# Transformer block: gated mixing with memory attention, projection, gated feed-forward, normalisations

A Trainium2 kernel in Tile, and a series of changes to it. Each change is traced through the code, then its result is given.

The first part walks over four chunks of 512 tokens: `v_half` builds the gating values, `scores`, `turn` and `read` attend to the memory, `mixed` and `gate` mix, and `project` adds the residual. The second part runs three passes over the tokens, with `up` forming the gated product by seven block products and `down` accumulating into the residual tiles. Outside `mixed`, `gating_constants`, the normalisations and the transposes, every fp32 operand is split into a high and a low float32r part, and three TensorE passes per product sum them in PSUM. ScalarE and VectorE evacuate PSUM, GpSimd, with VectorE beside it in the last pass, adds up the rows for the normalisations, and the DRAM tile `x1d` carries the result of the first part to the second. Data dependencies and slot waits are tracked for every tile, and `in_order` chains the TensorE instructions in the order of the code.

## The inputs

The reference program's inputs, by name, type and shape:

~~~text
x: float32 [1, 2048, 1024]
mem: float32 [1, 256, 1024]
a_w_in: float32 [1, 1024, 2304]
a_v_ln_g: float32 [1, 1024]
a_v_ln_b: float32 [1, 1024]
a_w_s: float32 [1, 8, 128, 128]
a_b_s: float32 [1, 8, 128]
b_w_in: float32 [0, 1024, 1536]
b_sinks: float32 [0, 16]
rel_bias: float32 [32, 16]
c_w_in: float32 [0, 1024, 2304]
c_conv_w: float32 [0, 31, 1024]
c_conv_b: float32 [0, 1024]
c_ln_g: float32 [0, 1024]
c_ln_b: float32 [0, 1024]
d_w_in: float32 [0, 1024, 3328]
d_conv_w: float32 [0, 3, 1024]
w_mem_kv: float32 [1, 1024, 512]
w_o: float32 [1, 1280, 1024]
ln1_g: float32 [1, 1024]
ln1_b: float32 [1, 1024]
ffn_w_in: float32 [1, 1024, 5632]
ffn_w_down: float32 [1, 2816, 1024]
ln2_g: float32 [1, 1024]
ln2_b: float32 [1, 1024]
~~~

## The kernel

This version passes the check below.

~~~python
import math
from contextlib import ExitStack
import numpy as np
import concourse.bass as bass
import concourse.tile as tile
from concourse import mybir
from concourse.masks import make_identity
from concourse._compat import with_exitstack
F32 = mybir.dt.float32
F32R = mybir.dt.float32r
AF = mybir.ActivationFunctionType
ALU = mybir.AluOpType
AX = mybir.AxisListType
P = 128
D = 1024
SEQ = 2048
MEM = 256
MIX = 1024
HEADS = 4
HD = 64
GROUPS = 8
DFF = 2816
KD = D // P
KB = (MIX + HEADS * HD) // P
NF = DFF // P
TC = 512
NCHUNK = SEQ // TC
FPASSES = (688, 680, 680)
FBLOCKS = (4, 4, 4, 4, 3, 3)
ALPHA = 2.0 ** 0.25
EPS = 1e-5
@with_exitstack
def trunk_kernel(ctx, tc, xT, memT, wv, wuq, ws, bs, vg, vb, wmk, wmv, wo,
                 ln1g, ln1b, w1, w2, ln2g, ln2b, outT):
    nc = tc.nc
    PSUM = bass.MemoryType.PSUM
    common = ctx.enter_context(tc.tile_pool(name="common", bufs=1))
    psum = ctx.enter_context(tc.tile_pool(name="psum", bufs=3, space=PSUM))
    dram = ctx.enter_context(tc.tile_pool(name="dram", bufs=1, space=bass.MemoryType.DRAM))
    last_on_pe = []
    def in_order(ins):
        if last_on_pe:
            tc.add_manual_dep(ins.ins, last_on_pe.pop().name,
                              mybir.DependencyInfo(mybir.DependencyClass.NoSync, mybir.DependencyReason.DATA),
                              reason="order of TensorE")
        last_on_pe.append(ins.ins)
    def matmul(*args, **kw):
        in_order(nc.tensor.matmul(*args, **kw))
    def transpose(*args):
        in_order(nc.tensor.transpose(*args))
    def ps(name):
        return psum.tile([P, 2, 512], F32, tag="ps", name=name)
    def ps1(name):
        return psum.tile([P, 512], F32, tag="ps1", bufs=2, name=name)
    def raw(shape, name):
        return common.tile(shape, F32, tag="raw", bufs=3, name=name)
    def split(hi, lo, src):
        nc.scalar.copy(hi, src)
        nc.vector.tensor_sub(lo, src, hi.bitcast(F32))
    def load_split(t, src, shape, name, pieces=1):
        r = raw([P, *shape], f"r_{name}")
        n = shape[0] // pieces
        for i in range(pieces):
            s = slice(i * n, (i + 1) * n)
            nc.sync.dma_start(out=r[:, s], in_=src[:, s])
            split(t[:, 0, s], t[:, 1, s], r[:, s])
    PASSES = ((0, 0), (0, 1), (1, 0))
    ident = common.tile([P, P], F32, tag="ident", name="ident")
    make_identity(nc, ident)
    ones = common.tile([P, P], F32, tag="ones", name="ones")
    nc.vector.memset(ones, 1.0)
    cols = {}
    for nm, src in (("vg", vg), ("vb", vb), ("l1g", ln1g), ("l1b", ln1b), ("l2g", ln2g), ("l2b", ln2b)):
        t = common.tile([P, KD], F32, tag=nm, name=nm)
        nc.gpsimd.dma_start(out=t, in_=src)
        cols[nm] = t
    x1d = dram.tile([D, SEQ], F32, tag="x1d", name="x1d")
    class Norm:
        def __init__(self, g, b, n, name, engines=(nc.gpsimd,)):
            self.g, self.b, self.n, self.name = cols[g], cols[b], n, name
            self.engines = engines
            self.ys, self.s, self.s2 = [], [], []
        def tile(self, tag, bufs):
            return common.tile([P, 512], F32, tag=tag, bufs=bufs, name=f"{tag}_{self.name}")[:, 0:self.n]
        def add(self, y, m0):
            for j in range(y.shape[1]):
                m, ne = m0 + j, len(self.engines)
                self.ys.append((y[:, j], m))
                if m < 2 * ne and m >= ne:
                    self.s.append(self.tile("s1", 2))
                    self.engines[m - ne].tensor_add(self.s[-1], self.ys[m - ne][0], y[:, j])
                elif m >= 2 * ne:
                    self.engines[m % ne].tensor_add(self.s[m % ne], self.s[m % ne], y[:, j])
        def centre(self):
            mp, ne = ps1(f"mean_{self.name}")[:, 0:self.n], len(self.engines)
            for i, s in enumerate(self.s):
                matmul(mp, ones, s, start=i == 0, stop=i == ne - 1)
            for y, m in self.ys:
                nc.vector.scalar_tensor_tensor(out=y, in0=mp, scalar=-1.0 / D, in1=y, op0=ALU.mult, op1=ALU.add)
                if m < ne:
                    self.s2.append(self.tile("s2", 2))
                    nc.scalar.activation(self.s2[m], y, AF.Square)
                else:
                    sq = self.tile("sq", 2)
                    nc.scalar.activation(sq, y, AF.Square)
                    self.engines[m % ne].tensor_add(self.s2[m % ne], self.s2[m % ne], sq)
        def scale(self, store):
            n, ne = self.n, len(self.engines)
            nb = next(b for b in range(1, n) if n % b == 0 and n <= b * P)
            q = n // nb
            vp = ps1(f"var_{self.name}")
            for j in range(nb):
                for i, s2 in enumerate(self.s2):
                    matmul(vp[0:q, j:j + 1], s2[:, j * q:(j + 1) * q], ones[:, 0:1],
                                     start=i == 0, stop=i == ne - 1)
            v, r, t = (common.tile([P, 4], F32, tag=f"ln_{x}", bufs=2, name=f"{x}_{self.name}")[0:q, 0:nb]
                       for x in "vrt")
            nc.vector.tensor_scalar(v, vp[0:q, 0:nb], 1.0 / D, EPS, ALU.mult, ALU.add)
            inv_sqrt(r, v, t)
            dg = common.tile([P, 4 * P], F32, tag="dg", name=f"dg_{self.name}")[0:q, 0:n]
            nc.vector.tensor_tensor(out=dg.rearrange("p (b t) -> p b t", b=nb),
                                    in0=ident[0:q, 0:q].unsqueeze(1).broadcast_to([q, nb, q]),
                                    in1=r.unsqueeze(2).broadcast_to([q, nb, q]), op=ALU.mult)
            rp = ps1(f"rstd_{self.name}")[:, 0:n]
            matmul(rp, ones[0:q, :], dg, start=True, stop=True)
            for y, m in self.ys:
                nc.vector.tensor_mul(y, y, rp)
                nc.scalar.activation(y, y, AF.Identity, scale=self.g[:, m:m + 1], bias=self.b[:, m:m + 1])
                store(y, m)
    def inv_sqrt(r, v, t):
        nc.scalar.activation(r, v, AF.Sqrt)
        nc.vector.reciprocal(r, r)
        nc.vector.tensor_mul(t, r, r)
        nc.vector.tensor_mul(t, t, v)
        nc.vector.tensor_scalar(t, t, -0.5, 1.5, ALU.mult, ALU.add)
        nc.vector.tensor_mul(r, r, t)
    with tc.tile_pool(name="rows", bufs=4, reuse_waits="tile") as yp_, \
            tc.tile_pool(name="mixer", bufs=1, reuse_waits="tile") as mx:
        kT = mx.tile([P, 2, 2, MEM], F32R, name="kT")
        vz = mx.tile([P, 2, 2, HEADS, P], F32R, name="vz")
        wm = mx.tile([P, GROUPS, P], F32, name="wm")
        bt = mx.tile([P, GROUPS, P], F32, name="bt")
        def wsp(shape, name):
            return mx.tile(shape, F32R, tag="wsp", bufs=3, name=name)
        def xs(shape, name):
            return mx.tile(shape, F32R, tag="xs", bufs=8, name=name)
        def gt(shape, name):
            return mx.tile(shape, F32R, tag="gt", bufs=5, name=name)
        def acc(shape, name):
            return yp_.tile(shape, F32, tag="acc", name=name)
        def load_weight(src, shape, name, pieces=1):
            w = wsp([P, 2, *shape], f"w_{name}")
            load_split(w, src, shape, name, pieces)
            return w
        def gating_constants():
            nc.gpsimd.dma_start(out=wm, in_=ws)
            nc.vector.memset(wm[64:128, :, 0:64], 0.0)
            bsb = acc([P, GROUPS, P], "bsb")
            nc.gpsimd.dma_start(out=bsb, in_=bs.broadcast_to([P, GROUPS, P]))
            rp = ps("rowsum")
            for h in range(2):
                matmul(rp[:, h, :], ones, wm[:, 4 * h:4 * h + 4, :], start=True, stop=True)
            for g in range(GROUPS):
                nc.vector.scalar_tensor_tensor(
                    out=bt[:, g, :], in0=rp[:, g // 4, (g % 4) * P:(g % 4 + 1) * P],
                    scalar=cols["vb"][:, g:g + 1], in1=bsb[:, g, :], op0=ALU.mult, op1=ALU.add)
        def memory_kv():
            mt = []
            for j in range(2):
                r = raw([P, 4, MEM], f"r_mem{j}")
                nc.sync.dma_start(out=r, in_=memT[:, 4 * j:4 * j + 4, :])
                t = xs([P, 2, 4, MEM], f"mem{j}")
                split(t[:, 0], t[:, 1], r)
                mt.append(t)
            kp = ps("kp")
            for m in range(2):
                w = load_weight(wmk[m], [KD, P], f"mk{m}")
                for k in range(KD):
                    for i, (a, b) in enumerate(PASSES):
                        matmul(kp[:, m, 0:MEM], w[:, a, k, :], mt[k // 4][:, b, k % 4, :],
                                         start=k == 0 and i == 0, stop=k == KD - 1 and i == 2)
            split(kT[:, 0], kT[:, 1], kp[:, :, 0:MEM])
            vp = ps("vp")
            for j in range(2):
                w = load_weight(wmv[:, 4 * j:4 * j + 4, :], [4, HEADS * HD], f"mv{j}")
                for k in range(4):
                    for c in range(2):
                        for i, (a, b) in enumerate(PASSES):
                            matmul(vp[:, c, 0:MEM], mt[j][:, a, k, c * P:(c + 1) * P], w[:, b, k, :],
                                             start=j == 0 and k == 0 and i == 0,
                                             stop=j == 1 and k == 3 and i == 2)
            nc.vector.memset(vz.bitcast(F32), 0.0)
            for par in range(2):
                for c in range(2):
                    src = vp[:, c, 0:MEM].rearrange("p (q r d) -> p q r d", r=2, d=HD)[:, :, par, :]
                    hi = vz[:, 0, c].rearrange("p (q r) x -> p q r x", r=2)[:, :, par, par * HD:(par + 1) * HD]
                    lo = vz[:, 1, c].rearrange("p (q r) x -> p q r x", r=2)[:, :, par, par * HD:(par + 1) * HD]
                    split(hi, lo, src)
        class Chunk:
            def __init__(self, c):
                self.c, self.t0 = c, c * TC
                self.xc = []
            def load_x(self, j):
                t = xs([P, 2, 2, TC], f"x{self.c}_{j}")
                load_split(t, xT[:, 2 * j:2 * j + 2, self.t0:self.t0 + TC], [2, TC], f"x{self.c}_{j}",
                           2 if self.c == j == 0 else 1)
                self.xc.append(t)
            def v_half(self, hooks):
                c = self.c
                self.z = z = [mx.tile([P, MIX], F32, tag="z", bufs=4, name=f"z{c}_{b}")
                              for b in range(4)]
                st = common.tile([P, 4, 2, 6], F32, tag="bst", name=f"bst{c}")
                mv = common.tile([P, 4, 2], F32, tag="mv", name=f"mv{c}")
                rs = common.tile([P, 4], F32, tag="rs", name=f"rs{c}")
                rt = common.tile([P, 4], F32, tag="rt", name=f"rt{c}")
                for h in range(2):
                    vps = [ps(f"v{c}_{h}_{i}") for i in range(2)]
                    for j in range(4):
                        if h == 0:
                            self.load_x(j)
                        first = c == h == j == 0
                        w = load_weight(wv[:, 2 * j:2 * j + 2, h * 512:(h + 1) * 512], [2, 512], f"v{c}_{h}_{j}",
                                        2 if first else 1)
                        order = [(b, k) for b in range(4) for k in range(2)]
                        for b, k in sorted(order, key=lambda x: x[1]) if first else order:
                            if True:
                                for i, (pa, pb) in enumerate(PASSES):
                                    matmul(vps[b // 2][:, b % 2, :],
                                                     self.xc[j][:, pa, k, b * P:(b + 1) * P], w[:, pb, k, :],
                                                     start=j == 0 and k == 0 and i == 0,
                                                     stop=j == 3 and k == 1 and i == 2)
                        if (h, j) in hooks:
                            hooks[h, j]()
                    for b in range(4):
                        zz = z[b][:, h * 512:(h + 1) * 512]
                        nc.scalar.activation(zz, vps[b // 2][:, b % 2, :], AF.Gelu_apprx_tanh)
                        nc.vector.bn_stats(st[:, b, h, :], zz)
                for b in range(4):
                    nc.vector.bn_aggr(mv[:, b, :], st[:, b])
                nc.vector.tensor_scalar(mv[:, :, 1], mv[:, :, 1], EPS, None, ALU.add)
                inv_sqrt(rs, mv[:, :, 1], rt)
                for b in range(4):
                    nc.vector.tensor_scalar(z[b], z[b], mv[:, b, 0:1], rs[:, b:b + 1], ALU.subtract, ALU.mult)
            def feature_major(self, p, tiles, name):
                for m, src in enumerate(tiles):
                    w = load_weight(src, [KD, P], f"{name}_{m}")
                    for k in range(KD):
                        for i, (a, b) in enumerate(PASSES):
                            matmul(p[:, m, :], w[:, a, k, :], self.xc[k // 2][:, b, k % 2, :],
                                             start=k == 0 and i == 0, stop=k == KD - 1 and i == 2)
            def queries(self):
                c = self.c
                qp = ps(f"q{c}")
                self.feature_major(qp, [wuq[8], wuq[9]], f"q{c}")
                self.q = xs([P, 2, 2, TC], f"qs{c}")
                split(self.q[:, 0], self.q[:, 1], qp)
                self.br = [gt([P, 2, 2, TC], f"br{c}_{j}") for j in range(5)]
                self.pT, self.pr = {}, {}
            def scores(self, b):
                c, q = self.c, self.q
                sp = ps(f"sc{c}_{b}")
                sv = sp.rearrange("p a (b m) -> p (a b) m", m=MEM)
                for h in range(HEADS):
                    rows = slice((h % 2) * HD, (h % 2 + 1) * HD)
                    for i, (pa, pb) in enumerate(PASSES):
                        matmul(sv[:, 2 * (h % 2) + h // 2, :], q[rows, pa, h // 2, b * P:(b + 1) * P],
                                         kT[rows, pb, h // 2, :], start=i == 0, stop=i == 2)
                mxv = common.tile([P, HEADS], F32, tag="mxv", bufs=2, name=f"mx{c}_{b}")
                sm = common.tile([P, HEADS], F32, tag="sm", bufs=2, name=f"sm{c}_{b}")
                nc.vector.reduce_max(mxv, sv, axis=AX.X)
                nc.vector.tensor_scalar(mxv, mxv, -(HD ** -0.5), None, ALU.mult)
                pr = self.pr[b] = acc([P, HEADS, MEM], f"p{c}_{b}")
                for h in range(HEADS):
                    nc.scalar.activation(pr[:, h, :], sv[:, h, :], AF.Exp, scale=HD ** -0.5,
                                         bias=mxv[:, h:h + 1], accum_out=sm[:, h:h + 1])
                nc.vector.reciprocal(sm, sm)
                nc.vector.tensor_tensor(out=pr, in0=pr, in1=sm.unsqueeze(2).broadcast_to([P, HEADS, MEM]),
                                        op=ALU.mult)
            def turn(self, b):
                c, pr = self.c, self.pr[b]
                hf, tt = divmod(b, 2)
                if tt == 0:
                    self.pT[hf] = [xs([P, 2, 2, 2, 256], f"pT{c}_{hf}_{i}") for i in range(2)]
                tp = ps(f"tp{c}_{b}")
                tv = tp.rearrange("p a (b m) -> p (a b) m", m=P)
                for h in range(HEADS):
                    for mc in range(2):
                        transpose(tv[:, 2 * h + mc, :],
                                            pr[:, 2 * (h % 2) + h // 2, mc * P:(mc + 1) * P], ident)
                for i in range(2):
                    hi, lo = (self.pT[hf][i][:, x].rearrange("p a b t -> p (a b) t")[:, :, tt * P:(tt + 1) * P]
                              for x in range(2))
                    split(hi, lo, tv[:, 4 * i:4 * i + 4, :])
            def read(self, hf):
                op = ps1(f"o{self.c}_{hf}").rearrange("p (i t) -> p i t", i=2)
                for i in range(2):
                    n = 0
                    for hh in range(2):
                        for mc in range(2):
                            for pa, pb in PASSES:
                                matmul(op[:, i, :], vz[:, pa, mc, 2 * i + hh, :],
                                                 self.pT[hf][i][:, pb, hh, mc, :], start=n == 0, stop=n == 11)
                                n += 1
                split(self.br[4][:, 0, :, hf * 256:(hf + 1) * 256], self.br[4][:, 1, :, hf * 256:(hf + 1) * 256], op)
            def mixed(self, j):
                c = self.c
                sp = ps(f"sg{c}_{j}")
                for m in range(2):
                    g = 2 * j + m
                    for b in range(4):
                        matmul(sp[:, m, b * P:(b + 1) * P], self.z[b][:, g * P:(g + 1) * P], wm[:, g, :],
                                         start=True, stop=True)
                self.t = acc([P, 2, TC], f"ta{c}_{j}")
                for m in range(2):
                    g = 2 * j + m
                    nc.vector.scalar_tensor_tensor(
                        out=self.t[:, m, :].rearrange("p (b i) -> p b i", i=P),
                        in0=sp[:, m, :].rearrange("p (b i) -> p b i", i=P), scalar=cols["vg"][:, g:g + 1],
                        in1=bt[:, g:g + 1, :].broadcast_to([P, 4, P]), op0=ALU.mult, op1=ALU.add)
            def gate(self, j):
                c = self.c
                up = ps(f"u{c}_{j}")
                self.feature_major(up, [wuq[2 * j], wuq[2 * j + 1]], f"u{c}_{j}")
                u = acc([P, 2, TC], f"ua{c}_{j}")
                nc.scalar.activation(u, up, AF.Gelu_apprx_tanh)
                nc.vector.tensor_mul(u, u, self.t)
                split(self.br[j][:, 0], self.br[j][:, 1], u)
            def project(self):
                c = self.c
                self.norm = Norm("l1g", "l1b", TC, f"a{c}")
                halves = ((8, 9, 0, 1, 2), (3, 4, 5, 6, 7))
                for j in range(4):
                    yp = ps(f"y{c}_{j}")
                    for m in range(2):
                        for part, ks in enumerate(halves):
                            w = load_weight(wo[2 * j + m, :, 5 * part:5 * part + 5, :], [5, P], f"o{c}_{j}_{m}_{part}")
                            for n, k in enumerate(ks):
                                for i, (a, b) in enumerate(PASSES):
                                    matmul(yp[:, m, :], w[:, a, n, :], self.br[k // 2][:, b, k % 2, :],
                                                     start=part == 0 and n == 0 and i == 0,
                                                     stop=part == 1 and n == 4 and i == 2)
                    y = acc([P, 2, TC], f"ya{c}_{j}")
                    for x in range(2):
                        nc.vector.scalar_tensor_tensor(out=y, in0=self.xc[j][:, x].bitcast(F32), scalar=ALPHA,
                                                       in1=(yp, y)[x], op0=ALU.mult, op1=ALU.add)
                    self.norm.add(y, 2 * j)
            def store(self, y, m):
                nc.sync.dma_start(out=x1d[m * P:(m + 1) * P, self.t0:self.t0 + TC], in_=y)
        late = None
        for c in range(NCHUNK):
            ch = Chunk(c)
            hooks = {}
            if late is not None:
                hooks = {(0, 1): late.norm.centre, (1, 0): lambda l=late: l.norm.scale(l.store)}
            ch.v_half(hooks)
            if c == 0:
                memory_kv()
                gating_constants()
            ch.queries()
            ch.mixed(0)
            ch.gate(0)
            ch.scores(0)
            ch.scores(1)
            ch.mixed(1)
            ch.gate(1)
            ch.turn(0)
            ch.turn(1)
            ch.scores(2)
            ch.scores(3)
            ch.mixed(2)
            ch.gate(2)
            ch.read(0)
            ch.turn(2)
            ch.turn(3)
            ch.mixed(3)
            ch.gate(3)
            ch.read(1)
            ch.project()
            late = ch
    with tc.tile_pool(name="sums", bufs=KD, reuse_waits="tile") as fa, \
            tc.tile_pool(name="ffn", bufs=1, reuse_waits="tile") as ff:
        class Pass:
            def __init__(self, no):
                self.no, self.t0, self.n = no, sum(FPASSES[:no]), FPASSES[no]
                self.h = self.n // 2
                self.x = {p: [] for p in range(1, 8)}
                self.ya = []
            def load(self, ks):
                no, n, h = self.no, self.n, self.h
                for k in ks:
                    r = [raw([P, n], f"r_f{no}_{k}_{i}") for i in range(2)]
                    for i in range(2):
                        k0 = (k + 4 * i) * P
                        nc.sync.dma_start(out=r[i], in_=x1d[k0:k0 + P, self.t0:self.t0 + n])
                    b11, b12, b21, b22 = r[0][:, 0:h], r[0][:, h:n], r[1][:, 0:h], r[1][:, h:n]
                    t1, t2, t3, t4 = (ff.tile([P, h], F32, tag="tmp", bufs=8, name=f"t{i}_{no}_{k}")
                                      for i in range(1, 5))
                    nc.vector.tensor_sub(t1, b12, b11)
                    nc.vector.tensor_sub(t2, b22, t1)
                    nc.gpsimd.tensor_sub(t3, b22, b12)
                    nc.vector.tensor_sub(t4, b21, t2)
                    for p, src in ((1, b11), (6, t2), (2, b21), (7, t3), (5, t1), (4, t4), (3, b22)):
                        t = ff.tile([P, 2, h], F32R, tag="xs", bufs=28, name=f"x{no}_{k}_{p}")
                        split(t[:, 0], t[:, 1], src)
                        self.x[p].append(t)
            def up(self, f):
                no, h = self.no, self.h
                ra, rb = (raw([P, KD, P], f"r_u{no}_{f}_{i}") for i in range(2))
                for i, r in enumerate((ra, rb)):
                    nc.sync.dma_start(out=r, in_=w1[i * NF + f])
                a11, a12, a21, a22 = ra[:, 0:4], ra[:, 4:8], rb[:, 0:4], rb[:, 4:8]
                s1, s2, s3, s4 = (ff.tile([P, 4, P], F32, tag="sums", bufs=4, name=f"s{i}_{no}_{f}")
                                  for i in range(1, 5))
                nc.gpsimd.tensor_add(s1, a21, a22)
                nc.gpsimd.tensor_sub(s2, s1, a11)
                nc.gpsimd.tensor_sub(s3, a11, a21)
                nc.gpsimd.tensor_sub(s4, a12, s2)
                pa, pb = ps(f"ha{no}_{f}"), ps(f"hb{no}_{f}")
                a0, a1, b0, b1 = (p[:, i, 0:h] for p in (pa, pb) for i in range(2))
                def product(no_, src, out, start, stop):
                    w = ff.tile([P, 2, 4, P], F32R, tag="wsp", bufs=7, name=f"w{no_}_{no}_{f}")
                    split(w[:, 0], w[:, 1], src)
                    for k in range(4):
                        for i, (a, b) in enumerate(PASSES):
                            matmul(out, w[:, a, k, :], self.x[no_][k][:, b],
                                             start=start and k == 0 and i == 0, stop=stop and k == 3 and i == 2,
                                             skip_group_check=True)
                def tmp(name):
                    return ff.tile([P, h], F32, tag="tmp", bufs=8, name=f"{name}_{no}_{f}")
                m1, u2, u3, c12, c21, c22 = (tmp(x) for x in ("m1", "u2", "u3", "c12", "c21", "c22"))
                product(1, a11, a0, True, False)
                nc.scalar.copy(m1, a0)
                product(6, s2, a1, True, True)
                nc.vector.tensor_add(u2, a1, m1)
                product(2, a12, a0, False, True)
                nc.scalar.activation(m1, a0, AF.Silu)
                product(7, s3, b0, True, False)
                nc.vector.tensor_add(u3, b0, u2)
                product(5, s1, b1, True, False)
                nc.vector.tensor_add(c22, b1, u3)
                product(4, a22, b0, False, True)
                nc.vector.tensor_add(c21, b0, u2)
                product(3, s4, b1, False, True)
                nc.vector.tensor_add(c12, b1, u2)
                nc.scalar.activation(c12, c12, AF.Silu)
                g = ff.tile([P, 2, self.n], F32R, tag="gt", bufs=5, name=f"g{no}_{f}")
                for i, (x, y) in enumerate(((m1, c21), (c12, c22))):
                    nc.vector.tensor_mul(y, y, x)
                    split(g[:, 0, i * h:(i + 1) * h], g[:, 1, i * h:(i + 1) * h], y)
                return g
            def residual(self):
                for m in range(KD):
                    y = fa.tile([P, self.n], F32, tag="acc", name=f"fa{self.no}_{m}")
                    nc.sync.dma_start(out=y, in_=x1d[m * P:(m + 1) * P, self.t0:self.t0 + self.n])
                    self.ya.append(y)
            def down(self, blk, gs, f0, cut, done):
                no, nb = self.no, len(gs)
                for ci, ranges in enumerate(cut):
                    for m in range(KD):
                        w = ff.tile([P, 2, nb, P], F32R, tag="wsp", bufs=7, name=f"wd{no}_{blk}_{m}_{ci}")
                        load_split(w, w2[m, :, f0:f0 + nb, :], [nb, P], f"d{no}_{blk}_{m}_{ci}")
                        p = ps(f"d{no}_{blk}_{m}_{ci}")
                        for k in range(nb):
                            for i, (a, b) in enumerate(PASSES):
                                for n, (ta, tb) in enumerate(ranges):
                                    matmul(p[:, n, 0:tb - ta], w[:, a, k, :], gs[k][:, b, ta:tb],
                                                     start=k == 0 and i == 0, stop=k == nb - 1 and i == 2)
                        ta, tb, n = ranges[0][0], ranges[-1][1], len(ranges)
                        y = self.ya[m][:, ta:tb].rearrange("p (n t) -> p n t", n=n)
                        p = p[:, 0:n, 0:(tb - ta) // n]
                        if blk == 0:
                            nc.vector.scalar_tensor_tensor(out=y, in0=y, scalar=ALPHA, in1=p,
                                                           op0=ALU.mult, op1=ALU.add)
                        else:
                            nc.vector.tensor_add(y, y, p)
                        done(ci, m)
            def norm(self, ta, tb, *engines):
                return Norm("l2g", "l2b", tb - ta, f"b{self.no}_{ta}", *engines)
            def store(self, ta, tb):
                return lambda y, m: nc.sync.dma_start(
                    out=outT[m * P:(m + 1) * P, self.t0 + ta:self.t0 + tb], in_=y)
        hooks = {0: late.norm.centre, 1: lambda l=late: l.norm.scale(l.store)}
        ffn = Pass(0)
        ffn.load(range(4))
        for no in range(len(FPASSES)):
            pa, ffn, h, n = ffn, None, FPASSES[no] // 2, FPASSES[no]
            whole = (((0, h), (h, n)),)
            f0 = 0
            for blk, nb in enumerate(FBLOCKS):
                gs = []
                for f in range(f0, f0 + nb):
                    gs.append(pa.up(f))
                    if f in hooks:
                        hooks.pop(f)()
                end = blk == len(FBLOCKS) - 1
                if blk == 0:
                    pa.residual()
                if not end:
                    pa.down(blk, gs, f0, whole, lambda ci, m: None)
                elif no < len(FPASSES) - 1:
                    ffn = Pass(no + 1)
                    norms = [pa.norm(0, h), pa.norm(h, n)]
                    def done(ci, m):
                        for i in range(2):
                            norms[i].add(pa.ya[m][:, i * h:(i + 1) * h].unsqueeze(1), m)
                        if m % 2:
                            ffn.load([m // 2])
                    pa.down(blk, gs, f0, whole, done)
                    st = [pa.store(0, h), pa.store(h, n)]
                    hooks = {0: norms[0].centre, 1: lambda: (norms[0].scale(st[0]), norms[1].centre()),
                             2: lambda: norms[1].scale(st[1])}
                else:
                    last = (((0, n - 256),), ((n - 256, n),))
                    norms = [pa.norm(*r[0], (nc.vector, nc.gpsimd)) for r in last]
                    def done(ci, m):
                        ta, tb = last[ci][0]
                        norms[ci].add(pa.ya[m][:, ta:tb].unsqueeze(1), m)
                        if ci and m == 2:
                            norms[ci - 1].centre()
                        if ci and m == 6:
                            norms[ci - 1].scale(pa.store(*last[ci - 1][0]))
                    pa.down(blk, gs, f0, last, done)
                    norms[-1].centre()
                    norms[-1].scale(pa.store(*last[-1][0]))
                f0 += nb
def kernel(**inputs):
    import concourse.bacc as bacc
    from concourse.bass_utils import run_bass_kernel_spmd
    f = {k: np.asarray(v) for k, v in inputs.items()}
    def c(a):
        return np.ascontiguousarray(a)
    def stationary(w):
        K, M = w.shape
        return c(w.reshape(K // P, P, M // P, P).transpose(2, 1, 0, 3))
    def rows(w):
        K, N = w.shape
        return c(w.reshape(K // P, P, N).transpose(1, 0, 2))
    def col(v):
        return c(v.reshape(-1, P).T)
    w_in = f["a_w_in"][0]
    w_mem = f["w_mem_kv"][0]
    arrays = {
        "xT": rows(f["x"][0].T),
        "memT": rows(f["mem"][0].T),
        "wv": rows(w_in[:, MIX:2 * MIX]),
        "wuq": stationary(np.concatenate([w_in[:, :MIX], w_in[:, 2 * MIX:]], axis=1)),
        "ws": c(f["a_w_s"][0].transpose(2, 0, 1)),
        "bs": c(f["a_b_s"][0][None]),
        "vg": col(f["a_v_ln_g"][0]),
        "vb": col(f["a_v_ln_b"][0]),
        "wmk": stationary(w_mem[:, :HEADS * HD]),
        "wmv": rows(w_mem[:, HEADS * HD:]),
        "wo": stationary(np.roll(f["w_o"][0], HEADS * HD, axis=0)),
        "ln1g": col(f["ln1_g"][0]),
        "ln1b": col(f["ln1_b"][0]),
        "w1": stationary(f["ffn_w_in"][0]),
        "w2": stationary(f["ffn_w_down"][0]),
        "ln2g": col(f["ln2_g"][0]),
        "ln2b": col(f["ln2_b"][0]),
    }
    nc = bacc.Bacc("TRN2", target_bir_lowering=False, num_devices=1)
    args = [nc.dram_tensor(f"in_{n}", a.shape, mybir.dt.from_np(a.dtype), kind="ExternalInput").ap()
            for n, a in arrays.items()]
    out = nc.dram_tensor("out_T", (D, SEQ), F32, kind="ExternalOutput").ap()
    with tile.TileContext(nc) as tc:
        trunk_kernel(tc, *args, out)
    r = run_bass_kernel_spmd(nc, [{f"in_{n}": a for n, a in arrays.items()}], core_ids=[0])
    return np.ascontiguousarray(r.results[0]["out_T"].T)[None]
~~~

## The check

Each version is built for the chip and then run in the instruction-level simulator with its race detector on. The run must end, and the outputs must be finite and agree with the reference within bounds. A version can fail by a data race (a PSUM bank conflict among them), a semaphore race, a deadlock, NaN or inf, wrong values, a read of memory that it has not written, or a refusal by the build. The simulator fills memory that was never written with NaN and refuses most reads of bytes that still belong to an earlier tile. Tile gives a tile its slot at its first write; tiles of one tag take their slots in the order in which the code first writes them, while other ready work may be reordered; a deadlock over slots is found when the kernel is built.

## Change 1, to the kernel above

~~~diff
--- before.py
+++ after.py
@@ -246,7 +246,7 @@
                     w = load_weight(src, [KD, P], f"{name}_{m}")
                     for k in range(KD):
                         for i, (a, b) in enumerate(PASSES):
-                            matmul(p[:, m, :], w[:, a, k, :], self.xc[k // 2][:, b, k % 2, :],
+                            nc.tensor.matmul(p[:, m, :], w[:, a, k, :], self.xc[k // 2][:, b, k % 2, :],
                                              start=k == 0 and i == 0, stop=k == KD - 1 and i == 2)
             def queries(self):
                 c = self.c
@@ -263,7 +263,7 @@
                 for h in range(HEADS):
                     rows = slice((h % 2) * HD, (h % 2 + 1) * HD)
                     for i, (pa, pb) in enumerate(PASSES):
-                        matmul(sv[:, 2 * (h % 2) + h // 2, :], q[rows, pa, h // 2, b * P:(b + 1) * P],
+                        nc.tensor.matmul(sv[:, 2 * (h % 2) + h // 2, :], q[rows, pa, h // 2, b * P:(b + 1) * P],
                                          kT[rows, pb, h // 2, :], start=i == 0, stop=i == 2)
                 mxv = common.tile([P, HEADS], F32, tag="mxv", bufs=2, name=f"mx{c}_{b}")
                 sm = common.tile([P, HEADS], F32, tag="sm", bufs=2, name=f"sm{c}_{b}")
@@ -285,7 +285,7 @@
                 tv = tp.rearrange("p a (b m) -> p (a b) m", m=P)
                 for h in range(HEADS):
                     for mc in range(2):
-                        transpose(tv[:, 2 * h + mc, :],
+                        nc.tensor.transpose(tv[:, 2 * h + mc, :],
                                             pr[:, 2 * (h % 2) + h // 2, mc * P:(mc + 1) * P], ident)
                 for i in range(2):
                     hi, lo = (self.pT[hf][i][:, x].rearrange("p a b t -> p (a b) t")[:, :, tt * P:(tt + 1) * P]
~~~

The matmuls of `feature_major` and `scores` and the transposes of `turn` are issued directly on `nc.tensor`, outside the chain that `in_order` builds. Two things are to be checked: whether the head groups that share a bank of `sp` each run from start to stop uninterrupted, and whether the three `ps` slots are always freed by work that chained and unchained TensorE instructions can still reach.

`scores` writes head `h` to index `2 * (h % 2) + h // 2` of `sv`, 256 columns each, so heads 0 and 2 share the first bank of `sp`, and heads 1 and 3 the second. A `start` matmul clears the written-bits of its whole bank in the 32-partition quadrants that it writes, as the Trainium skill states under PSUM — Partial Sum Buffer, so head 2 must not start between head 0's three passes. Both write one bank of one tile, and same-bank accesses of a tile keep code order without the chain. `feature_major` has a bank per `m`, and the transposes of `turn` accumulate nothing.

Every `ps` tile is read out inside the function that requests it, and at most two are open at once, against three slots. The other tags also fit in code order: `acc` reaches four of four (two `pr`, `self.t`, `u`) and `xs` seven of eight. First writes of a tag keep code order, and the chain is a subsequence of it. The earliest unissued instruction therefore waits only on issued work.

Verdict: it passes the check.

Result: the version passed the check.

## Change 2, to the kernel above

~~~diff
--- before.py
+++ after.py
@@ -479,7 +479,7 @@
             def store(self, ta, tb):
                 return lambda y, m: nc.sync.dma_start(
                     out=outT[m * P:(m + 1) * P, self.t0 + ta:self.t0 + tb], in_=y)
-        hooks = {0: late.norm.centre, 1: lambda l=late: l.norm.scale(l.store)}
+        hooks = {2: late.norm.centre, 3: lambda l=late: l.norm.scale(l.store)}
         ffn = Pass(0)
         ffn.load(range(4))
         for no in range(len(FPASSES)):
~~~

The last chunk's `late.norm.centre` and `late.norm.scale` now run after `up(2)` and `up(3)` of the first pass instead of after `up(0)` and `up(1)`. Two things are to be checked: whether nothing ordered before the moved `scale` needs the `rows` bytes that `late`'s `acc` tiles hold, and whether every load of `x1d` columns written by `late.store` follows that store.

`FBLOCKS[0]` is 4, so the first block runs `up(0)` to `up(3)`, pops hooks 2 and 3 inside that loop, and calls `pa.residual()` after it. `late`'s four `acc` tiles fill `rows`, 4 × 4096 = 16384 bytes. `sums` opens at the same base with 8 × 2752 = 22016 bytes, so it covers all of `rows`, and `ffn` begins behind it. The `sums` tiles are first written by `residual`, which the code places after `scale`. Before that, `load` and `up` need 28 of 28 `xs` slots, five of eight `tmp` and four of five `gt`, so none of them waits for `scale`.

`late` is chunk 3 and stores columns 1536 to 2047. Pass 0 reads columns 0 to 687 in `load` and `residual`, which chunks 0 and 1 wrote. Pass 1 reads 688 to 1367. Only pass 2, from column 1368 on, meets `late`'s columns, and its `load` is called in the last block of pass 1. `x1d` is a tracked tile, so that load waits for the store.

Verdict: it passes the check.

Result: the version passed the check.

## Change 3, on top of change 2

~~~diff
--- before.py
+++ after.py
@@ -35,7 +35,6 @@
     nc = tc.nc
     PSUM = bass.MemoryType.PSUM
     common = ctx.enter_context(tc.tile_pool(name="common", bufs=1))
-    psum = ctx.enter_context(tc.tile_pool(name="psum", bufs=3, space=PSUM))
     dram = ctx.enter_context(tc.tile_pool(name="dram", bufs=1, space=bass.MemoryType.DRAM))
     last_on_pe = []
     def in_order(ins):
@@ -48,10 +47,11 @@
         in_order(nc.tensor.matmul(*args, **kw))
     def transpose(*args):
         in_order(nc.tensor.transpose(*args))
+    banks = []
     def ps(name):
-        return psum.tile([P, 2, 512], F32, tag="ps", name=name)
+        return banks[-1].tile([P, 2, 512], F32, tag="ps", bufs=3, name=name)
     def ps1(name):
-        return psum.tile([P, 512], F32, tag="ps1", bufs=2, name=name)
+        return banks[-1].tile([P, 512], F32, tag="ps1", bufs=2 if len(banks) == 1 else 8, name=name)
     def raw(shape, name):
         return common.tile(shape, F32, tag="raw", bufs=3, name=name)
     def split(hi, lo, src):
@@ -135,7 +135,9 @@
         nc.vector.tensor_scalar(t, t, -0.5, 1.5, ALU.mult, ALU.add)
         nc.vector.tensor_mul(r, r, t)
     with tc.tile_pool(name="rows", bufs=4, reuse_waits="tile") as yp_, \
+            tc.tile_pool(name="psum", bufs=1, space=PSUM, reuse_waits="tile") as pp, \
             tc.tile_pool(name="mixer", bufs=1, reuse_waits="tile") as mx:
+        banks.append(pp)
         kT = mx.tile([P, 2, 2, MEM], F32R, name="kT")
         vz = mx.tile([P, 2, 2, HEADS, P], F32R, name="vz")
         wm = mx.tile([P, GROUPS, P], F32, name="wm")
@@ -378,7 +380,9 @@
             ch.project()
             late = ch
     with tc.tile_pool(name="sums", bufs=KD, reuse_waits="tile") as fa, \
+            tc.tile_pool(name="banks", bufs=1, space=PSUM, reuse_waits="tile") as pp, \
             tc.tile_pool(name="ffn", bufs=1, reuse_waits="tile") as ff:
+        banks.append(pp)
         class Pass:
             def __init__(self, no):
                 self.no, self.t0, self.n = no, sum(FPASSES[:no]), FPASSES[no]
@@ -415,8 +419,7 @@
                 nc.gpsimd.tensor_sub(s2, s1, a11)
                 nc.gpsimd.tensor_sub(s3, a11, a21)
                 nc.gpsimd.tensor_sub(s4, a12, s2)
-                pa, pb = ps(f"ha{no}_{f}"), ps(f"hb{no}_{f}")
-                a0, a1, b0, b1 = (p[:, i, 0:h] for p in (pa, pb) for i in range(2))
+                a0, a1, b0, b1 = (ps1(f"h{i}_{no}_{f}")[:, 0:h] for i in range(4))
                 def product(no_, src, out, start, stop):
                     w = ff.tile([P, 2, 4, P], F32R, tag="wsp", bufs=7, name=f"w{no_}_{no}_{f}")
                     split(w[:, 0], w[:, 1], src)
~~~

PSUM is split into a pool `psum` for the mixer and a pool `banks` for the feed-forward part, where `up` takes four `ps1` tiles in place of two `ps` tiles. Two things are to be checked: whether the `ps` and `ps1` slots requested from `banks` fit together in PSUM, and whether each `banks` tile's first write follows the last access to the `psum` tile beneath it.

After `banks.append(pp)` in the feed-forward part the list holds two pools, so `ps1` asks for eight slots of one bank. `up` takes its four accumulators there, and so does `Norm`. `down` still calls `ps(f"d{no}_{blk}_{m}_{ci}")`, which requests tag `ps` from the same pool with `bufs=3` and two banks per slot. Each tag has its own slots, so pool `banks` needs 3 × 2 + 8 × 1 = 14 banks of 2 KiB. PSUM has 8 banks, and six are missing even when nothing else is in it.

The mixer's pool `psum` sees a list of one, so it has 3 × 2 + 2 = 8 banks. It fits, and it closes before `banks` opens. Its last `ps` tiles, `y3_0` to `y3_3`, are read in `project`, and `late`'s mean, variance and rstd tiles come from `banks`. Every access beneath thus precedes the reuse in the code. This never comes into play: `banks` cannot be given addresses, and the build refuses that pool.

Verdict: the build refuses it.

Result: the version was refused by the build.

~~~text
ValueError: Not enough space for pool "banks" with 28 kb per partition, max_allocated=0 in MemoryType.PSUM. There was 8 banks left
  Pool allocated at kernel.py:383
  line 569, in kernel: trunk_kernel(tc, *args, out)
~~~

## Change 4, to the kernel above

~~~diff
--- before.py
+++ after.py
@@ -35,7 +35,6 @@
     nc = tc.nc
     PSUM = bass.MemoryType.PSUM
     common = ctx.enter_context(tc.tile_pool(name="common", bufs=1))
-    psum = ctx.enter_context(tc.tile_pool(name="psum", bufs=3, space=PSUM))
     dram = ctx.enter_context(tc.tile_pool(name="dram", bufs=1, space=bass.MemoryType.DRAM))
     last_on_pe = []
     def in_order(ins):
@@ -48,10 +47,11 @@
         in_order(nc.tensor.matmul(*args, **kw))
     def transpose(*args):
         in_order(nc.tensor.transpose(*args))
+    banks = []
     def ps(name):
-        return psum.tile([P, 2, 512], F32, tag="ps", name=name)
+        return banks[-1].tile([P, 2, 512], F32, tag="ps", bufs=3, name=name)
     def ps1(name):
-        return psum.tile([P, 512], F32, tag="ps1", bufs=2, name=name)
+        return banks[-1].tile([P, 512], F32, tag="ps1", bufs=2 if len(banks) == 1 else 8, name=name)
     def raw(shape, name):
         return common.tile(shape, F32, tag="raw", bufs=3, name=name)
     def split(hi, lo, src):
@@ -135,7 +135,9 @@
         nc.vector.tensor_scalar(t, t, -0.5, 1.5, ALU.mult, ALU.add)
         nc.vector.tensor_mul(r, r, t)
     with tc.tile_pool(name="rows", bufs=4, reuse_waits="tile") as yp_, \
+            tc.tile_pool(name="psum", bufs=1, space=PSUM, reuse_waits="tile") as pp, \
             tc.tile_pool(name="mixer", bufs=1, reuse_waits="tile") as mx:
+        banks.append(pp)
         kT = mx.tile([P, 2, 2, MEM], F32R, name="kT")
         vz = mx.tile([P, 2, 2, HEADS, P], F32R, name="vz")
         wm = mx.tile([P, GROUPS, P], F32, name="wm")
@@ -147,7 +149,7 @@
         def gt(shape, name):
             return mx.tile(shape, F32R, tag="gt", bufs=5, name=name)
         def acc(shape, name):
-            return yp_.tile(shape, F32, tag="acc", name=name)
+            return mx.tile(shape, F32, tag="acc", bufs=8, name=name)
         def load_weight(src, shape, name, pieces=1):
             w = wsp([P, 2, *shape], f"w_{name}")
             load_split(w, src, shape, name, pieces)
@@ -378,7 +380,9 @@
             ch.project()
             late = ch
     with tc.tile_pool(name="sums", bufs=KD, reuse_waits="tile") as fa, \
+            tc.tile_pool(name="banks", bufs=1, space=PSUM, reuse_waits="tile") as pp, \
             tc.tile_pool(name="ffn", bufs=1, reuse_waits="tile") as ff:
+        banks.append(pp)
         class Pass:
             def __init__(self, no):
                 self.no, self.t0, self.n = no, sum(FPASSES[:no]), FPASSES[no]
@@ -415,8 +419,7 @@
                 nc.gpsimd.tensor_sub(s2, s1, a11)
                 nc.gpsimd.tensor_sub(s3, a11, a21)
                 nc.gpsimd.tensor_sub(s4, a12, s2)
-                pa, pb = ps(f"ha{no}_{f}"), ps(f"hb{no}_{f}")
-                a0, a1, b0, b1 = (p[:, i, 0:h] for p in (pa, pb) for i in range(2))
+                a0, a1, b0, b1 = (ps1(f"h{i}_{no}_{f}")[:, 0:h] for i in range(4))
                 def product(no_, src, out, start, stop):
                     w = ff.tile([P, 2, 4, P], F32R, tag="wsp", bufs=7, name=f"w{no_}_{no}_{f}")
                     split(w[:, 0], w[:, 1], src)
@@ -459,20 +462,18 @@
                     for m in range(KD):
                         w = ff.tile([P, 2, nb, P], F32R, tag="wsp", bufs=7, name=f"wd{no}_{blk}_{m}_{ci}")
                         load_split(w, w2[m, :, f0:f0 + nb, :], [nb, P], f"d{no}_{blk}_{m}_{ci}")
-                        p = ps(f"d{no}_{blk}_{m}_{ci}")
-                        for k in range(nb):
-                            for i, (a, b) in enumerate(PASSES):
-                                for n, (ta, tb) in enumerate(ranges):
-                                    matmul(p[:, n, 0:tb - ta], w[:, a, k, :], gs[k][:, b, ta:tb],
-                                                     start=k == 0 and i == 0, stop=k == nb - 1 and i == 2)
-                        ta, tb, n = ranges[0][0], ranges[-1][1], len(ranges)
-                        y = self.ya[m][:, ta:tb].rearrange("p (n t) -> p n t", n=n)
-                        p = p[:, 0:n, 0:(tb - ta) // n]
-                        if blk == 0:
-                            nc.vector.scalar_tensor_tensor(out=y, in0=y, scalar=ALPHA, in1=p,
-                                                           op0=ALU.mult, op1=ALU.add)
-                        else:
-                            nc.vector.tensor_add(y, y, p)
+                        for n, (ta, tb) in enumerate(ranges):
+                            p = ps1(f"d{no}_{blk}_{m}_{ta}")[:, 0:tb - ta]
+                            for k in range(nb):
+                                for i, (a, b) in enumerate(PASSES):
+                                    matmul(p, w[:, a, k, :], gs[k][:, b, ta:tb],
+                                           start=k == 0 and i == 0, stop=k == nb - 1 and i == 2)
+                            y = self.ya[m][:, ta:tb]
+                            if blk == 0:
+                                nc.vector.scalar_tensor_tensor(out=y, in0=y, scalar=ALPHA, in1=p,
+                                                               op0=ALU.mult, op1=ALU.add)
+                            else:
+                                nc.vector.tensor_add(y, y, p)
                         done(ci, m)
             def norm(self, ta, tb, *engines):
                 return Norm("l2g", "l2b", tb - ta, f"b{self.no}_{ta}", *engines)
~~~

PSUM is split into pools `psum` and `banks`, `up` and `down` use single-bank `ps1` tiles, and the mixer's `acc` tiles move from `rows` to eight slots in `mixer`. Two things are to be checked: whether `mixer` with these slots fits in SBUF beside `common`, and whether no `sums` or `ffn` tile needed before `late.norm.scale` lies over `late`'s `acc` tiles.

`acc` now asks `mixer` for eight slots of 4 KiB, 32 KiB. The other tags are `xs` with 8 × 8 = 64, `gt` with 5 × 8 = 40, `wsp` with 3 × 8 = 24, `z` with 4 × 4 = 16, `vz` with 8, and `kT`, `wm` and `bt` with 4 each, together 164. `mixer` needs 196 KiB per partition.

The Trainium skill gives about 208 KiB usable under SBUF — State Buffer. `common` stays open beside it: 12 KiB of `raw`, 4 each for `s1`, `s2` and `sq`, 2 for `dg`, 1 for `ident` and `ones`, and small columns, more than 27 in all. `rows` has no tile left and takes nothing. Less than 181 KiB remain, so `mixer` is at least 15 KiB too large.

`late`'s four `y` tiles would lie inside `mixer`, with `sums` and `ffn` opening over it. Which of them lies over which depends on addresses, and `mixer` never gets any. PSUM is no obstacle: `psum` takes 8 banks and `banks` eight `ps1` slots. The build refuses the pool `mixer`.

Verdict: the build refuses it.

Result: the version was refused by the build.

~~~text
ValueError: Not enough space for pool "mixer" with 196 kb per partition, max_allocated=0 in MemoryType.SB. There was 180.0625 kb per partition left
  Pool allocated at kernel.py:139
  line 567, in kernel: trunk_kernel(tc, *args, out)
~~~

## Change 5, to the kernel above

~~~diff
--- before.py
+++ after.py
@@ -48,10 +48,11 @@
         in_order(nc.tensor.matmul(*args, **kw))
     def transpose(*args):
         in_order(nc.tensor.transpose(*args))
+    banks = []
     def ps(name):
-        return psum.tile([P, 2, 512], F32, tag="ps", name=name)
+        return banks[-1].tile([P, 2, 512], F32, tag="ps", bufs=3, name=name)
     def ps1(name):
-        return psum.tile([P, 512], F32, tag="ps1", bufs=2, name=name)
+        return banks[-1].tile([P, 512], F32, tag="ps1", bufs=2 if len(banks) == 1 else 8, name=name)
     def raw(shape, name):
         return common.tile(shape, F32, tag="raw", bufs=3, name=name)
     def split(hi, lo, src):
@@ -378,7 +379,9 @@
             ch.project()
             late = ch
     with tc.tile_pool(name="sums", bufs=KD, reuse_waits="tile") as fa, \
+            tc.tile_pool(name="banks", bufs=1, space=PSUM, reuse_waits="tile") as pp, \
             tc.tile_pool(name="ffn", bufs=1, reuse_waits="tile") as ff:
+        banks.append(pp)
         class Pass:
             def __init__(self, no):
                 self.no, self.t0, self.n = no, sum(FPASSES[:no]), FPASSES[no]
@@ -415,8 +418,7 @@
                 nc.gpsimd.tensor_sub(s2, s1, a11)
                 nc.gpsimd.tensor_sub(s3, a11, a21)
                 nc.gpsimd.tensor_sub(s4, a12, s2)
-                pa, pb = ps(f"ha{no}_{f}"), ps(f"hb{no}_{f}")
-                a0, a1, b0, b1 = (p[:, i, 0:h] for p in (pa, pb) for i in range(2))
+                a0, a1, b0, b1 = (ps1(f"h{i}_{no}_{f}")[:, 0:h] for i in range(4))
                 def product(no_, src, out, start, stop):
                     w = ff.tile([P, 2, 4, P], F32R, tag="wsp", bufs=7, name=f"w{no_}_{no}_{f}")
                     split(w[:, 0], w[:, 1], src)
~~~

`ps` and `ps1` now take tiles from the last pool in the list `banks`, a PSUM pool `banks` is opened for the feed-forward part, and `up` uses four `ps1` tiles. Two things are to be checked: whether the list `banks` holds a pool at every call of `ps` and `ps1`, and whether the slots of pool `banks` fit in PSUM beside those of `psum`.

`banks = []` is set in the set-up, and the only `banks.append(pp)` stands inside the feed-forward `with` block, after the chunk loop. Nothing before that loop calls `ps` or `ps1`. The first chunk has no hooks. Its `v_half` takes `z` from `mx` and the statistics from `common`, then evaluates `vps = [ps(f"v{c}_{h}_{i}") for i in range(2)]` with `c` and `h` at 0. `ps` indexes `banks[-1]` on a list without elements, so Python raises there and the trace of the kernel ends before its first matmul.

Capacity does not decide. Pool `psum` is still opened, but no call takes a tile from it. In the feed-forward part the list would hold one pool, so `len(banks) == 1` would give `ps1` two slots, and 3 × 2 + 2 = 8 banks are what PSUM has. `up` would manage with two slots, because `a0` and `a1` have their last reads before `b0` is written. None of this is reached, since the empty list is indexed in the first chunk.

Verdict: the build refuses it.

Result: the version was refused by the build.

~~~text
IndexError: list index out of range
  line 568, in kernel: trunk_kernel(tc, *args, out)
  line 356, in trunk_kernel: ch.v_half(hooks)
  line 218, in v_half: vps = [ps(f"v{c}_{h}_{i}") for i in range(2)]
  line 53, in ps: return banks[-1].tile([P, 2, 512], F32, tag="ps", bufs=3, name=name)
~~~

## Change 6, on top of change 2

~~~diff
--- before.py
+++ after.py
@@ -422,7 +422,7 @@
                     split(w[:, 0], w[:, 1], src)
                     for k in range(4):
                         for i, (a, b) in enumerate(PASSES):
-                            matmul(out, w[:, a, k, :], self.x[no_][k][:, b],
+                            nc.tensor.matmul(out, w[:, a, k, :], self.x[no_][k][:, b],
                                              start=start and k == 0 and i == 0, stop=stop and k == 3 and i == 2,
                                              skip_group_check=True)
                 def tmp(name):
@@ -450,7 +450,7 @@
                 return g
             def residual(self):
                 for m in range(KD):
-                    y = fa.tile([P, self.n], F32, tag="acc", name=f"fa{self.no}_{m}")
+                    y = ff.tile([P, self.n], F32, tag="acc", bufs=8, name=f"fa{self.no}_{m}")
                     nc.sync.dma_start(out=y, in_=x1d[m * P:(m + 1) * P, self.t0:self.t0 + self.n])
                     self.ya.append(y)
             def down(self, blk, gs, f0, cut, done):
@@ -463,7 +463,7 @@
                         for k in range(nb):
                             for i, (a, b) in enumerate(PASSES):
                                 for n, (ta, tb) in enumerate(ranges):
-                                    matmul(p[:, n, 0:tb - ta], w[:, a, k, :], gs[k][:, b, ta:tb],
+                                    nc.tensor.matmul(p[:, n, 0:tb - ta], w[:, a, k, :], gs[k][:, b, ta:tb],
                                                      start=k == 0 and i == 0, stop=k == nb - 1 and i == 2)
                         ta, tb, n = ranges[0][0], ranges[-1][1], len(ranges)
                         y = self.ya[m][:, ta:tb].rearrange("p (n t) -> p n t", n=n)
~~~

The matmuls of `product` and `down` leave the `in_order` chain, and the residual tiles move from the pool `sums` to eight `acc` slots in `ffn`. Two things are to be checked: whether `late.norm.centre` and `scale` can finish before any `ffn` tile lying over `late`'s `rows` bytes is needed, and whether accumulations into `a0`, `b0` and `b1` keep their order around the reads between products.

`sums` gets no tile any more, so `ffn` opens at the base of `rows`, and its `tmp` and `xs` slots lie over the 16 KiB of `late`'s four `acc` tiles. `load` therefore waits for `scale`. `product` and `down` bypass `in_order`, so the chained matmul ahead of `centre` is the last one of `project`, and `scale` follows `centre`. Both methods read `late`'s rows and take `s2`, `sq`, `ln_`, `dg` and `ps1` tiles, tags that `load` and `up` never use. The stores write columns 1536 to 2047 of `x1d`, and the `load` of pass 0 reads columns 0 to 687, so they need not wait for its reads either. No wait leads from `centre` or `scale` to `load` or its `raw` tiles. They finish first, the stores release the rows, and `load` goes on.

`a0` receives product 1, is copied to `m1`, receives product 2 and is read by Silu. `b0` takes 7 and 4, `b1` takes 5 and 3, with reads between. Each is one bank of one tile, so these accesses keep code order unchained. Only the first product of a bank sets `start`, the Trainium skill's PSUM — Partial Sum Buffer allows a synchronised read inside a group on hardware, and the matmuls of `product` set `skip_group_check=True`.

Verdict: it passes the check.

Result: the version passed the check.

## Change 7, to the kernel above

~~~diff
--- before.py
+++ after.py
@@ -35,7 +35,6 @@
     nc = tc.nc
     PSUM = bass.MemoryType.PSUM
     common = ctx.enter_context(tc.tile_pool(name="common", bufs=1))
-    psum = ctx.enter_context(tc.tile_pool(name="psum", bufs=3, space=PSUM))
     dram = ctx.enter_context(tc.tile_pool(name="dram", bufs=1, space=bass.MemoryType.DRAM))
     last_on_pe = []
     def in_order(ins):
@@ -48,10 +47,11 @@
         in_order(nc.tensor.matmul(*args, **kw))
     def transpose(*args):
         in_order(nc.tensor.transpose(*args))
+    banks = []
     def ps(name):
-        return psum.tile([P, 2, 512], F32, tag="ps", name=name)
+        return banks[-1].tile([P, 2, 512], F32, tag="ps", bufs=3, name=name)
     def ps1(name):
-        return psum.tile([P, 512], F32, tag="ps1", bufs=2, name=name)
+        return banks[-1].tile([P, 512], F32, tag="ps1", bufs=2 if len(banks) == 1 else 8, name=name)
     def raw(shape, name):
         return common.tile(shape, F32, tag="raw", bufs=3, name=name)
     def split(hi, lo, src):
@@ -135,7 +135,9 @@
         nc.vector.tensor_scalar(t, t, -0.5, 1.5, ALU.mult, ALU.add)
         nc.vector.tensor_mul(r, r, t)
     with tc.tile_pool(name="rows", bufs=4, reuse_waits="tile") as yp_, \
+            tc.tile_pool(name="psum", bufs=1, space=PSUM, reuse_waits="tile") as pp, \
             tc.tile_pool(name="mixer", bufs=1, reuse_waits="tile") as mx:
+        banks.append(pp)
         kT = mx.tile([P, 2, 2, MEM], F32R, name="kT")
         vz = mx.tile([P, 2, 2, HEADS, P], F32R, name="vz")
         wm = mx.tile([P, GROUPS, P], F32, name="wm")
@@ -378,7 +380,9 @@
             ch.project()
             late = ch
     with tc.tile_pool(name="sums", bufs=KD, reuse_waits="tile") as fa, \
+            tc.tile_pool(name="banks", bufs=1, space=PSUM, reuse_waits="tile") as pp, \
             tc.tile_pool(name="ffn", bufs=1, reuse_waits="tile") as ff:
+        banks.append(pp)
         class Pass:
             def __init__(self, no):
                 self.no, self.t0, self.n = no, sum(FPASSES[:no]), FPASSES[no]
@@ -415,8 +419,7 @@
                 nc.gpsimd.tensor_sub(s2, s1, a11)
                 nc.gpsimd.tensor_sub(s3, a11, a21)
                 nc.gpsimd.tensor_sub(s4, a12, s2)
-                pa, pb = ps(f"ha{no}_{f}"), ps(f"hb{no}_{f}")
-                a0, a1, b0, b1 = (p[:, i, 0:h] for p in (pa, pb) for i in range(2))
+                a0, a1, b0, b1 = (ps1(f"h{i}_{no}_{f}")[:, 0:h] for i in range(4))
                 def product(no_, src, out, start, stop):
                     w = ff.tile([P, 2, 4, P], F32R, tag="wsp", bufs=7, name=f"w{no_}_{no}_{f}")
                     split(w[:, 0], w[:, 1], src)
@@ -459,20 +462,18 @@
                     for m in range(KD):
                         w = ff.tile([P, 2, nb, P], F32R, tag="wsp", bufs=7, name=f"wd{no}_{blk}_{m}_{ci}")
                         load_split(w, w2[m, :, f0:f0 + nb, :], [nb, P], f"d{no}_{blk}_{m}_{ci}")
-                        p = ps(f"d{no}_{blk}_{m}_{ci}")
-                        for k in range(nb):
-                            for i, (a, b) in enumerate(PASSES):
-                                for n, (ta, tb) in enumerate(ranges):
-                                    matmul(p[:, n, 0:tb - ta], w[:, a, k, :], gs[k][:, b, ta:tb],
-                                                     start=k == 0 and i == 0, stop=k == nb - 1 and i == 2)
-                        ta, tb, n = ranges[0][0], ranges[-1][1], len(ranges)
-                        y = self.ya[m][:, ta:tb].rearrange("p (n t) -> p n t", n=n)
-                        p = p[:, 0:n, 0:(tb - ta) // n]
-                        if blk == 0:
-                            nc.vector.scalar_tensor_tensor(out=y, in0=y, scalar=ALPHA, in1=p,
-                                                           op0=ALU.mult, op1=ALU.add)
-                        else:
-                            nc.vector.tensor_add(y, y, p)
+                        for n, (ta, tb) in enumerate(ranges):
+                            p = ps1(f"d{no}_{blk}_{m}_{ta}")[:, 0:tb - ta]
+                            for k in range(nb):
+                                for i, (a, b) in enumerate(PASSES):
+                                    matmul(p, w[:, a, k, :], gs[k][:, b, ta:tb],
+                                           start=k == 0 and i == 0, stop=k == nb - 1 and i == 2)
+                            y = self.ya[m][:, ta:tb]
+                            if blk == 0:
+                                nc.vector.scalar_tensor_tensor(out=y, in0=y, scalar=ALPHA, in1=p,
+                                                               op0=ALU.mult, op1=ALU.add)
+                            else:
+                                nc.vector.tensor_add(y, y, p)
                         done(ci, m)
             def norm(self, ta, tb, *engines):
                 return Norm("l2g", "l2b", tb - ta, f"b{self.no}_{ta}", *engines)
~~~

PSUM is split into pools `psum` and `banks`, and in the feed-forward part `up` and `down` use single-bank `ps1` tiles, with `down` finishing one range before the next. Two things are to be checked: whether each `banks` tile's first write follows the last access to the `psum` tile beneath it, and whether the eight `ps1` slots shared by `up`, `down` and `Norm` free in chain order.

In the mixer the list holds one pool, so `psum` has three `ps` slots and two `ps1`, 8 banks. It closes before `banks` opens. Then the list holds two, and `up`, `down` and `Norm` all call `ps1`, eight slots of one bank; nothing there calls `ps`. The last `psum` tiles are `o3_1`, read by the split in `read(1)`, and `y3_0` to `y3_3`, read in `project`. `late.norm` takes its remaining tiles from `banks`. Every access beneath is earlier in the code, and with `reuse_waits="tile"` a first write waits for the tile it covers.

`up` reads `a0` and `a1` for the last time before it writes `b0`, so two of its tiles are live together. `centre` has one, `scale` finishes `vp` before `rp`, and `down` reads each `p` into `y` before the next range. No method leaves a `ps1` tile open. At every first write at most one earlier tile is live, against eight slots, and the chain is code order, so each wait is for earlier work. No bank has two groups open at once: in `vp`, `scale` closes the group of one column before the next column starts.

Verdict: it passes the check.

Result: the version passed the check.

## Change 8, on top of change 7

~~~diff
--- before.py
+++ after.py
@@ -35,6 +35,7 @@
     nc = tc.nc
     PSUM = bass.MemoryType.PSUM
     common = ctx.enter_context(tc.tile_pool(name="common", bufs=1))
+    psum = ctx.enter_context(tc.tile_pool(name="psum", bufs=3, space=PSUM))
     dram = ctx.enter_context(tc.tile_pool(name="dram", bufs=1, space=bass.MemoryType.DRAM))
     last_on_pe = []
     def in_order(ins):
@@ -47,11 +48,10 @@
         in_order(nc.tensor.matmul(*args, **kw))
     def transpose(*args):
         in_order(nc.tensor.transpose(*args))
-    banks = []
     def ps(name):
-        return banks[-1].tile([P, 2, 512], F32, tag="ps", bufs=3, name=name)
+        return psum.tile([P, 2, 512], F32, tag="ps", name=name)
     def ps1(name):
-        return banks[-1].tile([P, 512], F32, tag="ps1", bufs=2 if len(banks) == 1 else 8, name=name)
+        return psum.tile([P, 512], F32, tag="ps1", bufs=2, name=name)
     def raw(shape, name):
         return common.tile(shape, F32, tag="raw", bufs=3, name=name)
     def split(hi, lo, src):
@@ -135,9 +135,7 @@
         nc.vector.tensor_scalar(t, t, -0.5, 1.5, ALU.mult, ALU.add)
         nc.vector.tensor_mul(r, r, t)
     with tc.tile_pool(name="rows", bufs=4, reuse_waits="tile") as yp_, \
-            tc.tile_pool(name="psum", bufs=1, space=PSUM, reuse_waits="tile") as pp, \
             tc.tile_pool(name="mixer", bufs=1, reuse_waits="tile") as mx:
-        banks.append(pp)
         kT = mx.tile([P, 2, 2, MEM], F32R, name="kT")
         vz = mx.tile([P, 2, 2, HEADS, P], F32R, name="vz")
         wm = mx.tile([P, GROUPS, P], F32, name="wm")
@@ -380,9 +378,7 @@
             ch.project()
             late = ch
     with tc.tile_pool(name="sums", bufs=KD, reuse_waits="tile") as fa, \
-            tc.tile_pool(name="banks", bufs=1, space=PSUM, reuse_waits="tile") as pp, \
             tc.tile_pool(name="ffn", bufs=1, reuse_waits="tile") as ff:
-        banks.append(pp)
         class Pass:
             def __init__(self, no):
                 self.no, self.t0, self.n = no, sum(FPASSES[:no]), FPASSES[no]
@@ -419,7 +415,8 @@
                 nc.gpsimd.tensor_sub(s2, s1, a11)
                 nc.gpsimd.tensor_sub(s3, a11, a21)
                 nc.gpsimd.tensor_sub(s4, a12, s2)
-                a0, a1, b0, b1 = (ps1(f"h{i}_{no}_{f}")[:, 0:h] for i in range(4))
+                pa, pb = ps(f"ha{no}_{f}"), ps(f"hb{no}_{f}")
+                a0, a1, b0, b1 = (p[:, i, 0:h] for p in (pa, pb) for i in range(2))
                 def product(no_, src, out, start, stop):
                     w = ff.tile([P, 2, 4, P], F32R, tag="wsp", bufs=7, name=f"w{no_}_{no}_{f}")
                     split(w[:, 0], w[:, 1], src)
~~~

The single PSUM pool `psum` returns with three `ps` and two `ps1` slots, `up` takes `pa` and `pb` again, and `down` keeps its one-range `ps1` tiles. Two things are to be checked: whether the two `ps1` slots shared by `down`, `centre` and `scale` are always freed by work ordered ahead of the next first write, and whether `a0`, `a1`, `b0` and `b1` occupy separate banks.

`down` writes one `p` per range and reads it into `y` with `scalar_tensor_tensor` or `tensor_add` before the next `ps1` call. `done` comes after that read, so the `centre` and `scale` that it calls in the last pass find no open `p`. `centre` reads `mp` in all its rows before it returns. `scale` reads `vp` into `v` before `rp` is written, and reads `rp` out before it returns. In code order no earlier `ps1` tile is live at a first write, against two slots. The chain keeps TensorE in code order, so the matmuls that the readers freeing a slot depend on are all ahead of the next first write.

`pa` and `pb` are `[P, 2, 512]` F32, so each second index is 2048 bytes, one whole bank. `h` is 344 or 340 columns, so `a0`, `a1`, `b0` and `b1` lie in four banks. Product 6 starts in `a1` while `a0` is open, and product 5 in `b1` while `b0` is, and a start clears only its own bank. Three `ps` and two `ps1` slots make 8 banks.

Verdict: it passes the check.

Result: the version passed the check.
